# A change to a kernel

A Trainium2 kernel in Tile. Each change is traced through the code before it is run; then its result is given, and at the end why.

## The inputs

From the reference program:

~~~python
D_MODEL = 2048
BATCH = 1
SEQ = 512
DEPTH = 2
N_META = 16
CHUNK = 128
SUB = 16
EPS = 1e-6
RET_HEADS = 8
RET_DK = 128
RET_DV = 256
RET_QK = RET_HEADS * RET_DK
RET_W = RET_HEADS * RET_DV
ROPE_BASE = 10000.0
S5_W = 1024
S5_GH = 16
S5_G = S5_W // S5_GH
S5_P = 64
DT_MIN = 1e-3
DT_MAX = 1e-1
GLA_HEADS = 4
GLA_DK = 256
GLA_DV = 512
GLA_QK = GLA_HEADS * GLA_DK
GLA_W = GLA_HEADS * GLA_DV
GLA_RANK = 16
GLA_TAU = 16.0
IN_AB = 2 * RET_QK + 2 * RET_W + 2 * S5_W
OUT_AB = RET_W + S5_W
IN_C = 2 * GLA_QK + 2 * GLA_W + GLA_RANK
N_EVEN = (DEPTH + 1) // 2
N_ODD = DEPTH // 2
kernel_name = "hybrid_retention_s5_gla_meta"
_drawn_inputs = setup_inputs
def setup_inputs(seed: int = 0) -> dict:
    key = jax.random.key(seed)
    ks = jax.random.split(key, 24)
    f32 = jnp.float32
    def nrm(k, shape, scale):
        return jax.random.normal(k, shape, f32) * scale
    return {
        "x": nrm(ks[0], (BATCH, SEQ, D_MODEL), 1.0),
        "meta": nrm(ks[1], (N_META, D_MODEL), 1.0),
        "norm_ab_w": 1.0 + nrm(ks[2], (N_EVEN, D_MODEL), 0.02),
        "w_in_ab": nrm(ks[3], (N_EVEN, D_MODEL, IN_AB), D_MODEL ** -0.5),
        "ret_norm_w": 1.0 + nrm(ks[4], (N_EVEN, RET_W), 0.02),
        "s5_lam_re": -0.5 + nrm(ks[5], (N_EVEN, S5_G, S5_P), 0.01),
        "s5_lam_im": math.pi * jnp.arange(S5_P, dtype=f32) + nrm(ks[6], (N_EVEN, S5_G, S5_P), 0.01),
        "s5_log_dt": jax.random.uniform(ks[7], (N_EVEN, S5_G), f32, math.log(DT_MIN), math.log(DT_MAX)),
        "s5_b_re": nrm(ks[8], (N_EVEN, S5_G, S5_P, S5_GH), (2 * S5_GH) ** -0.5),
        "s5_b_im": nrm(ks[9], (N_EVEN, S5_G, S5_P, S5_GH), (2 * S5_GH) ** -0.5),
        "s5_c_re": nrm(ks[10], (N_EVEN, S5_G, S5_GH, S5_P), S5_P ** -0.5),
        "s5_c_im": nrm(ks[11], (N_EVEN, S5_G, S5_GH, S5_P), S5_P ** -0.5),
        "s5_d": nrm(ks[12], (N_EVEN, S5_W), 1.0),
        "s5_w_glu": nrm(ks[13], (N_EVEN, S5_W, S5_W), S5_W ** -0.5),
        "w_out_ab": nrm(ks[14], (N_EVEN, OUT_AB, D_MODEL), OUT_AB ** -0.5),
        "norm_c_w": 1.0 + nrm(ks[15], (N_ODD, D_MODEL), 0.02),
        "w_in_c": nrm(ks[16], (N_ODD, D_MODEL, IN_C), D_MODEL ** -0.5),
        "gla_w_gate": nrm(ks[17], (N_ODD, GLA_RANK, GLA_QK), GLA_RANK ** -0.5),
        "gla_b_gate": nrm(ks[18], (N_ODD, GLA_QK), 0.1),
        "gla_norm_w": 1.0 + nrm(ks[19], (N_ODD, GLA_W), 0.02),
        "w_out_c": nrm(ks[20], (N_ODD, GLA_W, D_MODEL), GLA_W ** -0.5),
        "final_norm_w": 1.0 + nrm(ks[21], (D_MODEL,), 0.02),
    }
def setup_inputs(seed=0):
    import zlib
    import numpy as np
    out = dict(_drawn_inputs(seed))
    spreads = {}
    factors = {'ret_norm_w': 5.05,
     's5_lam_re': 64.0,
     's5_lam_im': 38.4,
     's5_log_dt': 38.736,
     's5_b_re': 54.208,
     's5_b_im': 53.624,
     's5_c_re': 54.256,
     's5_c_im': 54.384,
     'norm_c_w': 2.833,
     'gla_b_gate': 2.754,
     'gla_norm_w': 18.443,
     'final_norm_w': 7.649}
    for name, (base, spread) in spreads.items():
        noise = np.random.default_rng([zlib.crc32(name.encode()), seed]).standard_normal(out[name].shape)
        drawn = base * np.exp(spread * noise) if base else spread * noise
        out[name] = __import__('jax').numpy.asarray(drawn.astype(out[name].dtype))
    for name, factor in factors.items():
        out[name] = (out[name] * factor).astype(out[name].dtype)
    return out
~~~

## The kernel

This version passes the check below. Parts that the changes do not touch are left out, as marked.

~~~python
import math
from contextlib import ExitStack
import numpy as np
import concourse.bass as bass
import concourse.tile as tile
from concourse import mybir
from concourse._compat import with_exitstack
F32 = mybir.dt.float32
F32R = mybir.dt.float32r
I32 = mybir.dt.int32
AF = mybir.ActivationFunctionType
ALU = mybir.AluOpType
AX = mybir.AxisListType
PSUM = bass.MemoryType.PSUM
DRAM = bass.MemoryType.DRAM
P = 128
D = 2048
KT = D // P
META = 16
SEQ = 512
L = META + SEQ
HALF = L // 2
NCH = SEQ // P
EPS = 1e-6
RH, RDK, RDV = 8, 128, 256
GH, GDK, GDV = 4, 256, 512
NG, GC, NP = 64, 16, 64
T = 8
NC8 = L // T
NPAIR = NG // 2
C_Q, C_K, C_V, C_ZA, C_U, C_ZB = 0, 1024, 2048, 4096, 6144, 7168
D_Q, D_K, D_V, D_Z, D_G = 0, 1024, 2048, 4096, 6144
GR = 16
MAGIC = 12582912.0
# ... lines 35 to 48 left out
    kdec = np.exp(lg[None, :] * (P - 1.0 - i[:, None])) * sc
# ... lines 50 to 66 left out
def tile_hybrid(ctx: ExitStack, tc: tile.TileContext, d: dict, out: bass.AP, dbg=None):
    nc = tc.nc
    V, A, PE, G = nc.vector, nc.scalar, nc.tensor, nc.gpsimd
# ... lines 70 to 72 left out
    cpool = es(tc.tile_pool(name="cpool", bufs=1, side="left"))
    wpool = es(tc.tile_pool(name="wpool", bufs=3, side="left"))
    xpool = es(tc.tile_pool(name="xpool", bufs=1, side="left"))
    dpool = es(tc.tile_pool(name="dpool", bufs=1, space=DRAM))
    psm = es(tc.tile_pool(name="psm", bufs=2, space=PSUM))
    psx = es(tc.tile_pool(name="psx", bufs=4, space=PSUM))
    def mx(name):
        return psx.tile([P, 512], F32, name=name, tag="mx")
    def tap(key, src, row0=None, n=None):
        if dbg is not None and key in dbg:
            dst = dbg[key]
            dma(dst if row0 is None else dst[row0:row0 + n], src)
    cst = cpool.tile([P, P + GC], F32, name="cst")
    ident = cst[:, :P]
    hmask = cst[:, P:P + GC]
    NV = 64
    voff = {}
    wv0 = cpool.tile([P, KT], F32, name="wv0")
    wv = cpool.tile([P, NV], F32, name="wv")
    def vec(nm, k):
        if nm == "norm_ab_w":
            return wv0[:, k:k + 1]
        return wv[:, voff[nm] + k:voff[nm] + k + 1]
    rb = cpool.tile([P, L], F32, name="rb")
    zcol = cpool.tile([P, 1], F32, name="zcol")
    V.memset(zcol, 0.0)
    def rsqrt(pool, ms, shape, np_, tag):
        v = pool.tile(shape, F32, name="rs_v", tag=tag + "v")
        V.tensor_scalar(v[:np_], ms, EPS, None, op0=ALU.add)
        y = pool.tile(shape, F32, name="rs_y", tag=tag + "y", bufs=2)
        V.tensor_scalar(y.bitcast(I32)[:np_], v.bitcast(I32)[:np_], -0.5, 1597463007.0, op0=ALU.mult, op1=ALU.add)
        for _ in range(3):
            t = pool.tile(shape, F32, name="rs_t", tag=tag + "t")
            V.scalar_tensor_tensor(t[:np_], y[:np_], -0.5, y[:np_], op0=ALU.mult, op1=ALU.mult)
            V.tensor_tensor(t[:np_], t[:np_], v[:np_], op=ALU.mult)
            y2 = pool.tile(shape, F32, name="rs_y", tag=tag + "y", bufs=2)
# ... lines 109 to 111 left out
    WPRI = 3000
    def panel_steps(res, wsrc, row0, col, xs, tok0=0, x0=None):
        nk = len(xs)
        x0 = tok0 if x0 is None else x0
        at = psm.tile([P, 2, 512], F32, name="acc", tag="mm")
# ... lines 117 to 122 left out
        CK = 4
        def load(kc):
            with tc.high_priority(offset=WPRI):
                wr = wpool.tile([P, CK, P], F32, name="wr")
                r = row0 + kc * CK * P
                dma(wr, wsrc[r:r + CK * P, col:col + P].rearrange("(k p) m -> p k m", p=P))
                wh = wpool.tile([P, CK, P], F32R, name="wh")
                wl = wpool.tile([P, CK, P], F32R, name="wl")
                A.copy(wh, wr)
                V.tensor_tensor(wl, wr, wh.bitcast(F32), op=ALU.subtract)
            return wh, wl
# ... lines 134 to 143 left out
        res.append(acc)
    def panel(*a, **kw):
        res = []
        for _ in panel_steps(res, *a, **kw):
            pass
        return res[0]
    def panel_pair(a, b):
        res = [], []
        for _ in zip(panel_steps(res[0], *a), panel_steps(res[1], *b), strict=True):
            pass
        return res[0][0], res[1][0]
    def early():
        return tc.high_priority(offset=WPRI)
    def halves(ap):
        return ap.rearrange("p (a b) -> p a b", a=2)
    xhl = [(xpool.tile([P, L], F32R, name=f"xh{k}"), xpool.tile([P, L], F32R, name=f"xl{k}")) for k in range(KT)]
    xT_d = dpool.tile([KT, P, L], F32, name="xT_d")
    NB = 6
    TB = L // NB
    r0a_cm = tc.tile_pool(name="r0a", bufs=1, side="right")
    r0a = r0a_cm.__enter__()
    cst0 = r0a.tile([P, 2 * L + RH * P + 3 * RH + P], F32, name="cst0")
# ... lines 166 to 169 left out
    kinv, kdec, kdecm = (cst0[:, o0 + j * RH:o0 + (j + 1) * RH] for j in range(3))
    causal = cst0[:, o0 + 3 * RH:o0 + 3 * RH + P]
    p0_cm = tc.tile_pool(name="p0", bufs=1, side="left")
    p0 = p0_cm.__enter__()
    vrow0 = p0.tile([KT, P], F32, name="vrow0")
    A.dma_start(vrow0, d["norm_ab_w"].rearrange("o (k p) -> (o k) p", p=P))
    vrows = p0.tile([NV, P], F32, name="vrows")
# ... lines 177 to 180 left out
        src = d[nm]
# ... lines 182 to 186 left out
    xt = [p0.tile([TB, D], F32, name="xt", tag="xt", bufs=6) for t in range(NB)]
    NS = 2
    with tc.high_priority(offset=10 * WPRI):
# ... lines 190 to 202 left out
    ssq = cpool.tile([TB, NB], F32, name="ssq")
    for k in range(KT):
        for hf in range(2):
# ... lines 206 to 213 left out
            raw = p0.tile([P, HALF], F32, name="raw", tag="raw", bufs=8)
# ... lines 215 to 222 left out
    for t in range(NB):
        junk = p0.tile([TB, D], F32, name="junk", tag="junk", bufs=2)
# ... lines 225 to 231 left out
    for t in range(NB):
        rsb = p0.tile([TB, P], F32, name="rsb", tag="rsb", bufs=2)
# ... lines 234 to 238 left out
    s5p_cm = tc.tile_pool(name="s5p", bufs=1, side="left")
    s5p = s5p_cm.__enter__()
    s5a_cm = tc.tile_pool(name="s5a", bufs=1, side="left")
# ... lines 242 to 247 left out
    u_d = dpool.tile([NG * GC, T, NC8], F32, name="u_d")
    k_d = dpool.tile([8, P, 8, T * GC], F32, name="k_d")
    y_d = dpool.tile([8, P, 8, NC8], F32, name="y_d")
    ca_d = dpool.tile([8, 2, NP, 2, 4, T * GC], F32, name="ca_d")
    x_d = dpool.tile([8, 2, NP, 2, 4, NC8], F32, name="x_d")
    yg_d = dpool.tile([8, P, L], F32, name="yg_d")
    U = s5a.tile([P, NG, NC8], F32, name="U")
    St = s5a.tile([P, 2, NPAIR, NC8], F32, name="St")
    def u_out(m, acc):
        ut = r0a.tile([P, T, NC8], F32, name="ut", tag="vf", bufs=3)
# ... lines 258 to 271 left out
    sb_cm = tc.tile_pool(name="sb", bufs=1, side="right")
    sb = sb_cm.__enter__()
    af = sb.tile([P, 4, NPAIR], F32, name="af")
    pw = sb.tile([P, T + 1, 2, NPAIR], F32, name="pw")
    A2 = s5p.tile([P, 2, 2, NPAIR], F32, name="A2")
    bb = [sb.tile([P, NPAIR, GC], F32, name=f"bb{j}") for j in range(2)]
    CT = [sb.tile([P, NPAIR, GC], F32, name=f"CT{j}") for j in range(2)]
    NQ = 32
    cnt = [0]
    def sm(shape=None, dt=F32):
        cnt[0] += 1
        return sd.tile(shape or [NQ, P], dt, name="z", tag="z", bufs=12)
    sd_cm = tc.tile_pool(name="sd", bufs=1, side="right")
    sd = sd_cm.__enter__()
    lr = sd.tile([NQ, P], F32, name="lr")
    li = sd.tile([NQ, P], F32, name="li")
    ld = sd.tile([NQ, 2], F32, name="ld")
    dma(lr, d["s5_lam_re"][0].rearrange("(r g) p -> r (g p)", g=2))
    dma(li, d["s5_lam_im"][0].rearrange("(r g) p -> r (g p)", g=2))
    dma(ld, d["s5_log_dt"][0].rearrange("(r g) -> r g", g=2))
    def ts(o, i, s1, s2, op0, op1=None):
        if op1 is None:
            V.tensor_scalar(o, i, s1, None, op0=op0)
        else:
            V.tensor_scalar(o, i, s1, s2, op0=op0, op1=op1)
    def tt(o, a, b, op):
        V.tensor_tensor(o, a, b, op=op)
    def stt(o, a, s, b, op0, op1):
        V.scalar_tensor_tensor(o, a, s, b, op0=op0, op1=op1)
    def dexp(o, x, shape):
# ... lines 302 to 321 left out
    def v2(ap):
        return ap.rearrange("r (g p) -> r g p", g=2)
    mag, th = sd.tile([NQ, P], F32, name="mag"), sm()
# ... lines 325 to 327 left out
    tr = sd.tile([NQ, P], F32, name="tr")
# ... lines 329 to 336 left out
    sn, hs = sd.tile([NQ, P], F32, name="sn"), sd.tile([NQ, P], F32, name="hs")
    A.activation(sn, tr, AF.Sin)
    A.activation(hs, tr, AF.Sin, scale=0.5)
    abf = sd.tile([NQ, 4, P], F32, name="abf")
    are, aim, fre, fim = (abf[:, j, :] for j in range(4))
# ... lines 342 to 368 left out
    def cmul(dst, a, b, n):
        bb = [b[:, j:j + 1, :].to_broadcast([P, n, NPAIR]) if n > 1 else b[:, j:j + 1, :] for j in range(2)]
        for j in range(2):
            q = sd.tile([P, 4, NPAIR], F32, name="cm", tag="cm", bufs=2)[:, :n]
            tt(q, a[:, :, 1, :], bb[1 - j], ALU.mult)
            tt(dst[:, :, j, :], a[:, :, 0, :], bb[j], ALU.mult)
            tt(dst[:, :, j, :], dst[:, :, j, :], q, ALU.add if j else ALU.subtract)
# ... lines 376 to 382 left out
    bt = [sd.tile([P, NPAIR, GC], F32, name="bt", tag="tmp", bufs=3) for j in range(2)]
# ... lines 384 to 388 left out
    for j in range(2):
        q = sd.tile([P, NPAIR, GC], F32, name="bq", tag="tmp", bufs=3)
# ... lines 391 to 393 left out
    for j, nm in enumerate(("s5_c_re", "s5_c_im")):
        csrc = d[nm][0].rearrange("(m g) h p -> m (g h) p", g=8)
        for mg in range(2):
            cl = sd.tile([P, 4, 2, NP], F32, name="cl", tag="tmp", bufs=3)
# ... lines 398 to 406 left out
    s1_cm = tc.tile_pool(name="s1", bufs=1, side="right")
    s1 = s1_cm.__enter__()
    def pwv(j, ps_):
        v = pw[:, 0:T, j, ps_][:, ::-1, :]
        return v.rearrange("p n r -> p r n").unsqueeze(3).to_broadcast([P, 4, T, GC])
    PT = {}
    for b4 in range(8):
        ps_ = slice(b4 * 4, b4 * 4 + 4)
        for j in range(2):
            o = s1.tile([P, 4, T, GC], F32, name="p1", tag="big", bufs=3)
            q = s1.tile([P, 4, T, GC], F32, name="p1q", tag="tmp", bufs=1)
            bv = [bb[i][:, ps_, :].unsqueeze(2).to_broadcast([P, 4, T, GC]) for i in range(2)]
            tt(q, bv[1], pwv(1 - j, ps_), ALU.mult)
            tt(o, bv[0], pwv(j, ps_), ALU.mult)
            tt(o, o, q, ALU.add if j else ALU.subtract)
            pp = mx("pp")
            for r in range(4):
                PE.transpose(pp[:, r * P:(r + 1) * P], o[:, r].rearrange("p t h -> p (t h)"), ident)
            w = s1.tile([P, 4, P], F32, name="P1T", tag="P1T", bufs=16)
            A.copy(w, pp.rearrange("p (r q) -> p r q", r=4))
            PT[b4, j] = w
    for m in range(2, 8):
        u_out(m, panel(w_in, 0, C_U + m * P, xhl))
    sk_cm = tc.tile_pool(name="sk", bufs=1, side="right")
    sk = sk_cm.__enter__()
    zero = sk.tile([P, T * GC], F32, name="zero")
    V.memset(zero, 0.0)
    for b4 in range(8):
        dma(k_d[b4], zero.unsqueeze(1).to_broadcast([P, 8, T * GC]))
    bbD = [[sk.tile([P, 4, 2, GC], F32, name=f"bbD{i}{j}") for j in range(2)] for i in range(2)]
# ... lines 437 to 439 left out
    for b4 in range(8):
        ps_ = slice(b4 * 4, b4 * 4 + 4)
        CA = []
        for j in range(2):
            o = sk.tile([P, 4, T + 1, GC], F32, name="CA", tag="CA", bufs=3)
            q = sk.tile([P, 4, T + 1, GC], F32, name="CAq", tag="tmp", bufs=1)
# ... lines 446 to 450 left out
            if j == 0:
                tt(o, o, q, ALU.subtract)
            else:
                stt(o.rearrange("p r n h -> p (r n h)"), o.rearrange("p r n h -> p (r n h)"), -1.0,
                    q.rearrange("p r n h -> p (r n h)"), ALU.mult, ALU.subtract)
            for g in range(2):
                dma(ca_d[b4, j, :, g], o[g * NP:(g + 1) * NP, :, 1:, :].rearrange("p r n h -> p r (n h)"))
            CA.append(o)
        bd = bbD[b4 % 2]
        for j in range(2):
            for g in range(2):
                A.copy(bd[j][g * NP:(g + 1) * NP, :, g, :], bb[j][g * NP:(g + 1) * NP, ps_, :])
        pk = mx("pk")
        for r in range(4):
# ... lines 465 to 468 left out
        kt = sk.tile([P, T * GC], F32, name="kt", tag="kt", bufs=1)
        A.copy(kt, pk[:, :P])
        stt(kt[:, :GC], hmask, vec("s5_d", b4), pk[:, :GC], ALU.mult, ALU.add)
        for t in range(T):
            dma(k_d[b4, t * GC:(t + 1) * GC, :, t * GC:].rearrange("h g f -> g h f"), kt[:, :(T - t) * GC])
    for b4 in range(8):
        ps_ = slice(b4 * 4, b4 * 4 + 4)
        for j in range(2):
            po = mx("po")
            for r in range(4):
                for g in range(2):
                    PE.matmul(po[g * NP:(g + 1) * NP, r * NC8:(r + 1) * NC8], PT[b4, j][:, r, g * NP:(g + 1) * NP],
                              U[:, (b4 * 4 + r) * 2 + g, :], start=True, stop=True)
            A.copy(St[:, j, ps_, :], po[:, :4 * NC8].rearrange("p (r c) -> p r c", r=4))
    sk_cm.__exit__(None, None, None)
    s1_cm.__exit__(None, None, None)
    sb_cm.__exit__(None, None, None)
    r0b_cm = tc.tile_pool(name="r0b", bufs=1, side="right")
    r0b = r0b_cm.__enter__()
    for c in range(1, NC8 - 1):
        prev = St[:, :, :, c - 1]
        q1 = s5p.tile([P, 2, NPAIR], F32, name="sc1", tag="sc", bufs=4)
        q2 = s5p.tile([P, 2, NPAIR], F32, name="sc2", tag="sc", bufs=4)
# ... lines 492 to 495 left out
    s2_cm = tc.tile_pool(name="s2", bufs=1, side="right")
    s2 = s2_cm.__enter__()
    NP3 = 3
    def state_out(b4):
        ps_ = slice(b4 * 4, b4 * 4 + 4)
        for j in range(2):
            dmab(x_d[b4, j].rearrange("p g r c -> g p (r c)"), St[:, j, ps_, :].rearrange("p r c -> p (r c)"))
    s5_in = {}
    def s5_load(b4):
        p3 = s2.tile([P, 8, T * GC], F32, name="p3", tag="p3", bufs=NP3)
        ca = s2.tile([P, 2, 4, T * GC], F32, name="ca", tag="ca", bufs=NP3)
        dma(p3, k_d[b4])
        dma(ca, ca_d[b4].rearrange("j p g r f -> (j p) g r f"))
        s5_in[b4] = p3, ca
    def s5_out(b4):
        if b4 == 0:
            for b in range(2):
                state_out(b)
        p3, ca = s5_in.pop(b4)
        xs = s2.tile([P, 2, 4, NC8], F32, name="xs", tag="xs", bufs=NP3)
        dmab(xs, x_d[b4].rearrange("j p g r c -> (j p) g r c"))
        if b4 < 6:
            state_out(b4 + 2)
        Y = s2.tile([P, 8, NC8], F32, name="Y", tag="Y", bufs=2)
        py = [mx("py0"), mx("py1")]
        for r in range(4):
            for g in range(2):
                hs = (slice(0, 64), slice(64, P))
                for ms in hs:
                    PE.matmul(py[g][ms, r * NC8:(r + 1) * NC8], p3[:, 2 * r + g, ms],
                              U[:, (b4 * 4 + r) * 2 + g, :], start=True, stop=False)
                for ms in hs:
                    PE.matmul(py[g][ms, r * NC8 + 1:(r + 1) * NC8], ca[:, g, r, ms],
                              xs[:, g, r, :NC8 - 1], start=False, stop=True)
        for g in range(2):
            A.copy(Y.rearrange("p (r g) c -> p r g c", g=2)[:, :, g, :],
                   py[g][:, :4 * NC8].rearrange("p (r c) -> p r c", r=4))
        dmab(y_d[b4], Y)
        if b4 + NP3 < 8:
            s5_load(b4 + NP3)
    def out_proj_panel(wsrc, row0, os, m, tok0=0):
        acc = panel(wsrc, row0, m * P, os, tok0=tok0, x0=0)
        hv = halves(h[m][:, tok0:])
        with early():
            tt(hv, acc, hv, ALU.add)
    def out_proj(wsrc, row0, os, tok0=0, after=None):
        for m in range(KT):
            out_proj_panel(wsrc, row0, os, m, tok0)
            if after is not None:
                after(m)
    def split(pool, src, n, tag, bufs, scale=None):
        oh = pool.tile([P, n], F32R, name="oh", tag=tag + "h", bufs=bufs)
        ol = pool.tile([P, n], F32R, name="ol", tag=tag + "l", bufs=bufs)
        A.copy(oh, src)
        tt(ol, src, oh.bitcast(F32), ALU.subtract)
        return oh, ol
    S0, S1, S2 = (slice(j * 32, j * 32 + META) for j in range(3))
    SK = 64 + META
    def stacked(pool, name, n):
        t = pool.tile([SK, n], F32R, name=name)
        V.tensor_copy(t, zcol[:SK].to_broadcast([SK, n]))
        return t
    def stack_a(t, src, scale=None):
        for rows in (S0, S1):
            if scale is None:
                A.copy(t[rows], src)
            else:
                A.activation(t[rows], src, AF.Copy, scale=scale)
        if scale is None:
            tt(t[S2], src, t.bitcast(F32)[S0], ALU.subtract)
        else:
            stt(t[S2], src, scale, t.bitcast(F32)[S0], ALU.mult, ALU.subtract)
    def stack_b(t, src):
        for rows in (S0, S2):
            A.copy(t[rows], src)
        tt(t[S1], src, t.bitcast(F32)[S0], ALU.subtract)
    NF0, NF1 = 3, 7
    def s5_gelu():
        for m in range(8):
            yt = fpool.tile([P, T, NC8], F32, name="yt", tag="f", bufs=NF0)
            for t in range(T):
                dma(yt[:, t, :], y_d[m, t * GC:(t + 1) * GC].rearrange("h g c -> g h c"))
            yg = fpool.tile([P, L], F32, name="yg", tag="f", bufs=NF0)
            A.activation(yg.rearrange("p (c t) -> p c t", t=T), yt.rearrange("p t c -> p c t"), AF.Gelu_apprx_tanh)
            dma(yg_d[m], yg)
    def rope(col, decay=None):
        acc = panel(w_in, 0, col, xhl)
        q = r0a.tile([P, L], F32, name="q", tag="qk", bufs=4)
        sw = r0a.tile([P, L], F32, name="sw", tag="vf", bufs=3)
        with early():
            A.copy(halves(sw)[0:64], acc[64:128])
            A.copy(halves(sw)[64:128], acc[0:64])
            tt(halves(q), acc, halves(ropc), ALU.mult)
        tt(sw, sw, rops, ALU.mult)
        tt(q, q, sw, ALU.add)
        if decay is not None:
            tt(q[:, :META], q[:, :META], decay[:, :META], ALU.mult)
            qc = q[:, META:].rearrange("p (c i) -> p c i", c=NCH)
            tt(qc, qc, decay.unsqueeze(1).to_broadcast([P, NCH, P]), ALU.mult)
        return q
    def toks(c):
        return slice(META + c * P, META + (c + 1) * P)
    lg = np.log1p(-np.exp2(-5.0 - np.arange(RH)))
    def ret_panels(hd, order="kqvvzz", after=lambda n: None):
        vtm = vtm3
        res, sz, nv = {}, [], 0
        for n, what in enumerate(order):
            if what == "k":
                res[what] = rope(C_K + hd * RDK)
            elif what == "q":
                res[what] = rope(C_Q + hd * RDK, qdec[:, hd, :])
            elif what == "v":
                if nv == 0:
                    vt = r0b.tile([P, NCH, RDV], F32, name="vt", tag="vt", bufs=1)
                fs = slice(nv * P, (nv + 1) * P)
                acc = panel(w_in, 0, C_V + hd * RDV + nv * P, xhl)
                vf = r0a.tile([P, L], F32, name="vf", tag="vf", bufs=3)
                with early():
                    tt(halves(vf), acc, rbh, ALU.mult)
                pt = mx("pvt")
                for c in range(NCH):
                    PE.transpose(pt[:, c * P:(c + 1) * P], vf[:, toks(c)], ident)
                A.copy(vt[:, :, fs], pt.rearrange("p (c f) -> p c f", c=NCH))
                pm = mx("pvm")
                PE.transpose(pm[:META, :P], vf[:, :META], ident)
                stack_b(vtm[:, fs], pm[:META, :P])
                nv += 1
            else:
                acc = panel(w_in, 0, C_ZA + hd * RDV + len(sz) * P, xhl)
                z = r0b.tile([P, L], F32, name="sz", tag="sz", bufs=4)
                with early():
                    tt(halves(z), acc, rbh, ALU.mult)
                A.activation(z, z, AF.Silu)
                sz.append(z)
            after(n)
        return res["k"], res["q"], vt, vtm, sz
    def ret_mix(hd, k_, q_, vt, vtm, sz):
        kw = r0b.tile([P, NCH - 1, P], F32, name="kw", tag="kw", bufs=1)
        pt = mx("pkt")
        for c in range(NCH - 1):
            PE.transpose(pt[:, c * P:(c + 1) * P], k_[:, toks(c)], ident)
        PE.transpose(pt[:META, 3 * P:4 * P], k_[:, :META], ident)
        A.activation(kw, pt[:, :3 * P].rearrange("p (c f) -> p c f", c=3), AF.Copy, scale=kdec[:, hd:hd + 1])
        stack_a(kwm3, pt[:META, 3 * P:], kdecm[:META, hd:hd + 1])
        st = r0b.tile([P, NCH, P], F32, name="st", tag="st", bufs=2)
        stm = r0b.tile([META, META], F32, name="stm", tag="stm", bufs=1)
        pt = mx("ps")
        for c in range(NCH):
            PE.matmul(pt[:, c * P:(c + 1) * P], k_[:, toks(c)], q_[:, toks(c)], start=True, stop=True)
        stt(st, pt.rearrange("p (c i) -> p c i", c=NCH), kinv[:, hd:hd + 1],
            causal.unsqueeze(1).to_broadcast([P, NCH, P]), ALU.mult, ALU.mult)
        pt = mx("psm")
        PE.matmul(pt[:META, :META], k_[:, :META], q_[:, :META], start=True, stop=True)
        stt(stm, pt[:META, :META], kinv[:META, hd:hd + 1], causal[:META, :META], ALU.mult, ALU.mult)
        stack_a(stm3, stm)
        on = r0b.tile([P, NCH, RDV], F32, name="on", tag="on", bufs=1)
        onm = r0b.tile([META, RDV], F32, name="onm", tag="onm", bufs=1)
        sq = r0b.tile([P, NCH + 1], F32, name="sq", tag="sq", bufs=2)
        V.memset(sq[:, NCH:], 0.0)
        po = mx("pom")
        PE.matmul(po[:META, :RDV], stm3, vtm, start=True, stop=True)
        A.copy(onm, po[:META, :RDV])
        S = None
        for c in range(NCH):
            pkv = mx("pkv")
            if c == 0:
                PE.matmul(pkv[:, :RDV], kwm3, vtm, start=True, stop=True)
            else:
                PE.matmul(pkv[:, :RDV], kw[:, c - 1, :], vt[:, c - 1, :], start=True, stop=True)
            S2 = r0b.tile([P, RDV], F32, name="S", tag="S", bufs=2)
            if c == 0:
                A.copy(S2, pkv[:, :RDV])
            else:
                stt(S2, S, float(np.exp(lg[hd] * P)), pkv[:, :RDV], ALU.mult, ALU.add)
            S = S2
            po = mx("po")
            PE.matmul(po[:, :RDV], st[:, c, :], vt[:, c, :], start=True, stop=False)
            PE.matmul(po[:, :RDV], q_[:, toks(c)], S, start=False, stop=True)
            A.copy(on[:, c, :], po[:, :RDV])
        jk = r0b.tile([P, RDV], F32, name="jk", tag="jk", bufs=1)
        for c in range(NCH):
            A.activation(jk, on[:, c, :], AF.Square, accum_out=sq[:, c:c + 1])
        A.activation(jk[:META], onm, AF.Square, accum_out=sq[:META, NCH:])
        ts(sq, sq, 1.0 / RDV, None, ALU.mult)
        rs = rsqrt(r0b, sq, [P, NCH + 1], P, "rs1")
        for c in range(NCH):
            ts(on[:, c, :], on[:, c, :], rs[:, c:c + 1], None, ALU.mult)
        ts(onm, onm, rs[:META, NCH:], None, ALU.mult)
        return on, onm, sz
    def ret_fin(hd, O, on, onm, sz):
        for j in range(2):
            pt, pm = mx("pot"), mx("pom2")
            for c in range(NCH):
                PE.transpose(pt[:, c * P:(c + 1) * P], on[:, c, j * P:(j + 1) * P], ident)
            PE.transpose(pm[:, :META], onm[:, j * P:(j + 1) * P], ident[:META, :META])
            of = r0a.tile([P, L], F32, name="of", tag="vf", bufs=3)
            w_ = vec("ret_norm_w", hd * 2 + j)
            stt(of[:, META:], pt, w_, sz[j][:, META:], ALU.mult, ALU.mult)
            stt(of[:, :META], pm[:, :META], w_, sz[j][:, :META], ALU.mult, ALU.mult)
            tap("oaT", of, (hd * 2 + j) * P, P)
            O.append(split(opool, of, L, "O", 4))
    kwm3, stm3 = stacked(r0b, "kwm3", P), stacked(r0b, "stm3", META)
    vtm3 = stacked(r0b, "vtm3", RDV)
    p_0 = ret_panels(0)
    with early():
        m_0 = ret_mix(0, *p_0)
    for b4 in range(NP3):
        s5_load(b4)
    steps = {4: (0, 1, 2), 5: (3, 4, 5, 6, 7)}
    p_1 = ret_panels(1, "zkqzvv", lambda n: [s5_out(b4) for b4 in steps.get(n, ())])
    s2_cm.__exit__(None, None, None)
    s5a_cm.__exit__(None, None, None)
    s5p_cm.__exit__(None, None, None)
    if dbg is not None and "y_d" in dbg:
        dma(dbg["y_d"], y_d[:, :, :, :])
    hpool = es(tc.tile_pool(name="hpool", bufs=1, side="left"))
    h = []
    for k in range(KT):
        t = hpool.tile([P, L], F32, name=f"h{k}")
        dma(t, xT_d[k])
        h.append(t)
    opool_cm = tc.tile_pool(name="opool", bufs=1, side="left")
    opool = opool_cm.__enter__()
    fpool_cm = tc.tile_pool(name="fpool", bufs=1, side="left")
    fpool = fpool_cm.__enter__()
    O = []
    cur = p_1
    for hd in range(1, RH):
        def before(n):
            if n == 0:
                if hd == 1:
                    ret_fin(0, O, *m_0)
                before.mixed = ret_mix(hd, *cur)
            elif n == 1:
                ret_fin(hd, O, *before.mixed)
        if hd < RH - 1:
# ... lines 732 to 736 left out
        if hd % 2 == 1 and hd < RH - 1:
            out_proj(w_out, (hd - 1) * RDV, O)
            O = []
        if hd == 2:
            s5_gelu()
    pend = (w_out, (RH - 2) * RDV, O)
    fpool_cm.__exit__(None, None, None)
    r0b_cm.__exit__(None, None, None)
    r0a_cm.__exit__(None, None, None)
    r1p_cm = tc.tile_pool(name="r1p", bufs=1, side="right", reuse_waits="tile")
    r1p = r1p_cm.__enter__()
    fpool_cm = tc.tile_pool(name="fpool2", bufs=1, side="left", reuse_waits="tile")
    fpool = fpool_cm.__enter__()
    yhl = []
    for m in range(8):
        yg = fpool.tile([P, L], F32, name="yg", tag="f", bufs=NF1)
        dma(yg, yg_d[m])
        yhl.append(split(r1p, yg, L, "y", 8))
    def glu(grp):
        res = []
        for m4 in range(4):
            m = grp * 4 + m4
            acc = panel(w_in, 0, C_ZB + m * P, xhl)
            z = fpool.tile([P, L], F32, name="zb", tag="f", bufs=NF1)
            with early():
                tt(halves(z), acc, rbh, ALU.mult)
            A.activation(z, z, AF.Silu)
            res.append(z)
        for m4 in range(4):
            m = grp * 4 + m4
            z = res[m4]
            acc = panel(d["s5_w_glu"][0], 0, m * P, yhl)
            sg = fpool.tile([P, L], F32, name="sg", tag="f", bufs=NF1)
# ... lines 770 to 779 left out
    O = [split(opool, z, L, "O", 4) for z in ob]
    ob = glu(1)
    out_proj(w_out, RDV * RH, O)
    O = [split(r1p, z, L, "O", 4) for z in ob]
    sqa = hpool.tile([P, L], F32, name="sqa")
    GM = 32 + GR
    wgc = []
    wr = fpool.tile([P, L], F32, name="wr", tag="f", bufs=NF1)[:, :KT * GR].rearrange("p (k m) -> p k m", k=KT)
    dma(wr, d["w_in_c"][0, :, D_G:D_G + GR].rearrange("(k p) m -> p k m", p=P))
    for q in range(2):
        w = fpool.tile([P, L], F32, name="wgc", tag="f", bufs=NF1).bitcast(F32R)
        w = w[:, :8 * GM].rearrange("p (k m) -> p k m", k=8)
        wq = wr[:, q * 8:(q + 1) * 8, :]
        V.tensor_copy(w[:, :, GR:32], zcol.unsqueeze(2).to_broadcast([P, 8, 32 - GR]))
        A.copy(w[:, :, :GR], wq)
        tt(w[:, :, 32:], wq, w.bitcast(F32)[:, :, :GR], ALU.subtract)
        wgc.append(w)
    def finish(m):
        xh, xl = xhl[m]
        w_ = vec("norm_c_w", m)
        A.activation(xh, h[m], AF.Copy, scale=w_)
        stt(xl, h[m], w_, xh.bitcast(F32), ALU.mult, ALU.subtract)
        if m == 0:
            A.activation(sqa, h[m], AF.Square)
        else:
            s = fpool.tile([P, L], F32, name="s", tag="f", bufs=NF1)
            A.activation(s, h[m], AF.Square)
            (G if m < KT - 2 else V).tensor_tensor(sqa, sqa, s, op=ALU.add)
        tap("h1T", h[m], m * P, P)
    out_proj(w_out, 2048 + 512, O, after=finish)
    r1p_cm.__exit__(None, None, None)
    if dbg is not None and dbg.get("stop") == "l0":
        return
    w_in = d["w_in_c"][0]
    w_out = d["w_out_c"][0]
    glow = stacked(hpool, "glow", L)
    one = hpool.tile([P, 1], F32, name="one")
    V.memset(one, 1.0)
    accg = psm.tile([P, 2, 512], F32, name="accg", tag="mm")
    for k in range(KT):
        for xi, x in enumerate(xhl[k]):
            for hf in range(2):
                PE.matmul(accg[:GM, hf, :HALF], wgc[k // 8][:, k % 8, :], x[:, hf * HALF:(hf + 1) * HALF],
                          start=(k + xi == 0), stop=(k == KT - 1 and xi == 1))
    accg = accg[:, :, :HALF]
    fpool_cm.__exit__(None, None, None)
    opool_cm.__exit__(None, None, None)
    pq = mx("pq")
    sq = hpool.tile([P, NCH + 1], F32, name="sq1")
    V.memset(sq, 0.0)
    for c in range(NCH):
        PE.matmul(pq[:, c:c + 1], sqa[:, toks(c)], one, start=True, stop=True)
    PE.matmul(pq[:META, NCH:NCH + 1], sqa[:, :META], one, start=True, stop=True)
    ts(sq[:, :NCH], pq[:, :NCH], 1.0 / D, None, ALU.mult)
    ts(sq[:META, NCH:], pq[:META, NCH:NCH + 1], 1.0 / D, None, ALU.mult)
    rs = rsqrt(hpool, sq, [P, NCH + 1], P, "rs2")
    gz_cm = tc.tile_pool(name="gz", bufs=1, side="right", reuse_waits="tile")
    gz = gz_cm.__enter__()
    rsb = gz.tile([P, NCH + 1, P], F32, name="rsb")
    V.tensor_copy(rsb, rs.unsqueeze(2).to_broadcast([P, NCH + 1, P]))
    pr, prm = mx("pr"), mx("prm")
    for c in range(NCH):
        PE.matmul(pr[:, c * P:(c + 1) * P], rsb[:, c, :], ident, start=True, stop=True)
    PE.matmul(prm[:, :META], rsb[:META, NCH, :], ident[:META, :META], start=True, stop=True)
    A.copy(rb[:, META:], pr)
    A.copy(rb[:, :META], prm[:, :META])
    g_ = gz.tile([GR, L], F32, name="g_")
    A.copy(halves(g_), accg[32:32 + GR])
    tt(halves(g_), accg[:GR], halves(g_), ALU.add)
    tt(g_, g_, rb[:GR], ALU.mult)
    stack_b(glow, g_)
    gz_cm.__exit__(None, None, None)
    gp = es(tc.tile_pool(name="gp", bufs=1, side="right", reuse_waits="tile"))
    NL, NT = 7, 7
    cst1 = gp.tile([P, NL * 64 + P], F32, name="cst1")
# ... lines 855 to 857 left out
    def gt(name, tag, bufs, shape=None):
        return gp.tile(shape or [P, L], F32, name=name, tag=tag, bufs=bufs)
# ... lines 860 to 863 left out
    def last_weights(f4):
        for k in range(4):
            tag, bufs = (("q", 2), ("S", 2))[k % 2]
            wr = gt("wr", tag, bufs, [P, 512])
            r = (GH - 1) * GDV + k * P
            dma(wr, w_out[r:r + P, f4 * 512:(f4 + 1) * 512])
            wh, wl = (t[:, :512] for t in xhl[f4 * 4 + k])
            A.copy(wh, wr)
            tt(wl, wr, wh.bitcast(F32), ALU.subtract)
            w3[f4].append((wh, wl))
    def last_norm():
        for f4, (tag, bufs) in enumerate((("k", 2), ("k", 2), ("b", 2), ("b", 2))):
            wb.append(gt("wb", tag, bufs))
            dma(wb[f4][:, :512], d["final_norm_w"][f4 * 512:(f4 + 1) * 512].unsqueeze(0).to_broadcast([P, 512]))
    def turn_group(f4):
        pts = []
        for c in range(NCH):
            pt = mx("pf")
            for f in range(4):
                PE.transpose(pt[:, f * P:(f + 1) * P], h[f4 * 4 + f][:, toks(c)], ident)
            pts.append(pt)
        for c in range(NCH):
            if c % 2:
                V.tensor_copy(h[f4 * 4 + c][:, :512], pts[c])
            else:
                A.copy(h[f4 * 4 + c][:, :512], pts[c])
    def evac(parts, src):
        if len(parts) == 1:
            A.copy(parts[0], src)
        else:
            A.copy(parts[0].bitcast(F32R), src)
            tt(parts[1].bitcast(F32R), src, parts[0], ALU.subtract)
    def products(o, pairs):
        todo = []
        for a, b in pairs:
            if len(a) == 1:
                todo.append((a[0], b[0]))
            else:
                (ah, al), (bh, bl) = ([t.bitcast(F32R) for t in x] for x in (a, b))
                todo += [(ah, bh), (ah, bl), (al, bh)]
        for n, (a, b) in enumerate(todo):
            PE.matmul(o, a, b, start=(n == 0), stop=(n == len(todo) - 1))
    def gate(hd, on, zs):
        O = []
        for j in range(4):
            pt = mx("pot")
            for c in range(NCH):
                PE.transpose(pt[:, c * P:(c + 1) * P], on[c][:, j * P:(j + 1) * P], ident)
            of = gt("of", "tmp", NT, [P, SEQ])
            stt(of, pt, vec("gla_norm_w", hd * 4 + j), zs[j], ALU.mult, ALU.mult)
            tap("ogT", of, (hd * 4 + j) * P, P)
            if hd < GH - 1:
                if j == 0:
                    ohl = [gt("o_", tag, 1, [P, NCH, GDV]) for tag in ("Oh", "Ol")]
                oh, ol = (t[:, j, :].bitcast(F32R) for t in ohl)
            else:
                if j == 0:
                    o4 = gt("o4", "vt", 1, [P, NCH, GDV])
                tag, bufs = (("S", 2), ("q", 2))[j // 2]
                oh, ol = o4[:, j, :].bitcast(F32R), gt("o_", tag, bufs, [P, SEQ]).bitcast(F32R)
            A.copy(oh, of)
            tt(ol, of, oh.bitcast(F32), ALU.subtract)
            O.append((oh, ol))
        return O
    def gate_weights(hd):
        wr = gt("wr", "tmp", NT)[:GR, :GDK]
        dma(wr, d["gla_w_gate"][0, :, hd * GDK:(hd + 1) * GDK])
        stack_a(wg, wr)
    done = None
    gate_weights(0)
    for hd in range(GH):
        bs = []
        for j in range(2):
# ... lines 937 to 940 left out
            for hf in range(2):
                sl = slice(hf * HALF, (hf + 1) * HALF)
                PE.matmul(px[hf][:, :HALF], wg[:, j * P:(j + 1) * P], glow[:, sl], start=True, stop=True)
                A.activation(e[:, sl], px[hf][:, :HALF], AF.Abs, bias=vec("gla_b_gate", f))
                ts(la[:, sl], px[hf][:, :HALF], vec("gla_b_gate", f), 0.0, ALU.add, ALU.min)
            A.activation(e, e, AF.Exp, scale=-1.0)
            A.activation(e, e, AF.Ln, bias=1.0)
            tt(la, la, e, ALU.subtract)
            b = gt("b", "b", 2)
            for lo, hi in [(0, META)] + [(META + c * P, META + (c + 1) * P) for c in range(NCH)]:
                V.tensor_tensor_scan(b[:, lo:hi], one.to_broadcast([P, hi - lo]), la[:, lo:hi], 0.0,
                                     op0=ALU.mult, op1=ALU.add)
            bs.append((b, la))
        if hd < GH - 1:
            gate_weights(hd + 1)
        ks, qs = [], []
        odd = []
        for j in range(2):
            acc = panel(w_in, 0, D_K + hd * GDK + j * P, xhl)
            k_ = gt("k", "k", 2)
            with early():
                tt(halves(k_), acc, rbh, ALU.mult)
            ks.append(k_)
        for j in range(2):
            acc = panel(w_in, 0, D_Q + hd * GDK + j * P, xhl, tok0=META)
            q_ = gt("q", "q", 2, [P, SEQ])
            with early():
                stt(halves(q_), acc, 1.0 / 16, rbm, ALU.mult, ALU.mult)
            qs.append(q_)
        if done is not None:
            O = gate(*done)
        st = gt("st", "st", 1, [P, SEQ])
        G.memset(st, 0.0)
        pd, p1 = mx("pd"), mx("p1")
        for j in range(2):
            b, la = bs[j]
            qo = gt("qo", "qh", 2, [P, SEQ])[:, :SEQ // 2]
            ev = lambda ap: ap[:, META:].rearrange("p (n two) -> p n two", two=2)[:, :, 1]
            A.activation(qo, ev(la), AF.Exp, scale=1.0 / 16)
            tt(qo, qo, qs[j].rearrange("p (n two) -> p n two", two=2)[:, :, 1], ALU.mult)
            odd.append(qo)
        for c in range(NCH):
            for j in range(2):
                PE.matmul(pd[:, c * P:(c + 1) * P], ks[j][:, toks(c)], qs[j][:, c * P:(c + 1) * P],
                          start=(j == 0), stop=(j == 1))
        for c in range(NCH):
            for j in range(2):
                for r in (0, 64):
                    PE.matmul(p1[r:r + 64, c * 64:(c + 1) * 64], ks[j][:, META + c * P + r:META + c * P + r + 64],
                              odd[j][:, c * 64:(c + 1) * 64], start=(j == 0), stop=(j == 1))
        stv = st.rearrange("p (c i) -> p c i", c=NCH)
        V.copy_predicated(stv, dmask.unsqueeze(1).to_broadcast([P, NCH, P]), pd.rearrange("p (c i) -> p c i", c=NCH))
        def place(sz, lv, ps):
            nb = 64 // sz
            n = 64 if sz == 64 else P
            o = st[:n].rearrange("p (c b two s) -> p c b two s", c=NCH, two=2, s=sz)[:, :, :, 1, :]
            m_ = lmask[lv][:n].rearrange("p (b s) -> p b s", s=sz).unsqueeze(1).to_broadcast([n, NCH, nb, sz])
            V.copy_predicated(o, m_, ps[:n, :NCH * 64].rearrange("p (c b s) -> p c b s", c=NCH, s=sz))
        place(1, NL - 1, p1)
        for lv, sz in enumerate((64, 32, 16, 8, 4, 2)):
            NBk = SEQ // (2 * sz)
            kh, qh = [], []
            for j in range(2):
                b = bs[j][0][:, META:].rearrange("p (n two s) -> p n two s", two=2, s=sz)
                ref = b[:, :, 0, sz - 1].unsqueeze(2).to_broadcast([P, NBk, sz])
                e = gt("E", "tmp", NT, [P, SEQ])
                ev_ = e.rearrange("p (n two s) -> p n two s", two=2, s=sz)
                tt(ev_[:, :, 0, :], ref, b[:, :, 0, :], ALU.subtract)
                tt(ev_[:, :, 1, :], b[:, :, 1, :], ref, ALU.subtract)
                A.activation(e, e, AF.Exp, scale=1.0 / 16)
                q_ = gt("qh", "qh", 2, [P, SEQ])[:, :SEQ // 2]
                tt(q_.rearrange("p (n s) -> p n s", s=sz), ev_[:, :, 1, :],
                   qs[j].rearrange("p (n two s) -> p n two s", two=2, s=sz)[:, :, 1, :], ALU.mult)
# ... lines 1014 to 1023 left out
        parts = 2 if hd < GH - 1 else 1
        kwt = [gt("kwt", f"kwt{i}", 1, [P, NCH - 1, GDK]) for i in range(parts)]
        decs = []
        NK = META + (NCH - 1) * P
# ... lines 1028 to 1050 left out
        vt = [gt("vt", tag, 1, [P, NCH, GDV]) for tag in (("Oh", "Ol") if parts == 2 else ("vt",))]
# ... lines 1052 to 1081 left out
        S = []
# ... lines 1083 to 1091 left out
        on = []
# ... lines 1093 to 1153 left out
_INS = ["x", "meta", "norm_ab_w", "w_in_ab", "ret_norm_w", "s5_lam_re", "s5_lam_im", "s5_log_dt",
        "s5_b_re", "s5_b_im", "s5_c_re", "s5_c_im", "s5_d", "s5_w_glu", "w_out_ab",
        "norm_c_w", "w_in_c", "gla_w_gate", "gla_b_gate", "gla_norm_w", "w_out_c", "final_norm_w"]
def kernel(**inputs):
# ... lines 1158 to 1163 left out
    for name, a in data.items():
        arrays[f"in_{name}_dram"] = a
        args[name] = nc.dram_tensor(f"in_{name}_dram", a.shape, mybir.dt.from_np(a.dtype), kind="ExternalInput").ap()
    out = nc.dram_tensor("out_dram", (1, SEQ, D), F32, kind="ExternalOutput").ap()
# ... lines 1168 to 1172 left out
~~~

## The check

Each version is built for the chip and then run in the instruction-level simulator with its race detector on. The run must end, and the outputs must be finite and agree with the reference within bounds. A version can fail by a data race, a semaphore race, a deadlock, NaN or inf, wrong values, a read of memory that it has not written, or a refusal by the build. The simulator fills memory that was never written with NaN and refuses most reads of bytes that still belong to an earlier tile. Tile gives a tile its slot at its first write; tiles of one tag take their slots in the order in which the code first writes them, while other ready work may be reordered; a deadlock over slots is found when the kernel is built.

## Change 1, to the kernel above

~~~diff
--- before.py
+++ after.py
@@ -516,7 +516,7 @@
         dmab(xs, x_d[b4].rearrange("j p g r c -> (j p) g r c"))
         if b4 < 6:
             state_out(b4 + 2)
-        Y = s2.tile([P, 8, NC8], F32, name="Y", tag="Y", bufs=2)
+        Y = s2.tile([P, 8, NC8], F32, name="Y", tag="Y", bufs=1)
         py = [mx("py0"), mx("py1")]
         for r in range(4):
             for g in range(2):
@@ -569,13 +569,33 @@
         for rows in (S0, S2):
             A.copy(t[rows], src)
         tt(t[S1], src, t.bitcast(F32)[S0], ALU.subtract)
-    NF0, NF1 = 3, 7
+    def evac(parts, src, scale=None):
+        hi = parts[0].bitcast(F32R) if len(parts) == 2 else parts[0]
+        if scale is None:
+            A.copy(hi, src)
+        else:
+            A.activation(hi, src, AF.Copy, scale=scale)
+        if len(parts) == 2 and scale is None:
+            tt(parts[1].bitcast(F32R), src, parts[0], ALU.subtract)
+        elif len(parts) == 2:
+            stt(parts[1].bitcast(F32R), src, scale, parts[0], ALU.mult, ALU.subtract)
+    def products(o, pairs):
+        todo = []
+        for a, b in pairs:
+            if len(a) == 1:
+                todo.append((a[0], b[0]))
+            else:
+                (ah, al), (bh, bl) = ([t.bitcast(F32R) for t in x] for x in (a, b))
+                todo += [(ah, bh), (ah, bl), (al, bh)]
+        for n, (a, b) in enumerate(todo):
+            PE.matmul(o, a, b, start=(n == 0), stop=(n == len(todo) - 1))
+    NF0, NF1 = 1, 7
     def s5_gelu():
         for m in range(8):
             yt = fpool.tile([P, T, NC8], F32, name="yt", tag="f", bufs=NF0)
             for t in range(T):
                 dma(yt[:, t, :], y_d[m, t * GC:(t + 1) * GC].rearrange("h g c -> g h c"))
-            yg = fpool.tile([P, L], F32, name="yg", tag="f", bufs=NF0)
+            yg = r0a.tile([P, L], F32, name="yg", tag="vf", bufs=3)
             A.activation(yg.rearrange("p (c t) -> p c t", t=T), yt.rearrange("p t c -> p c t"), AF.Gelu_apprx_tanh)
             dma(yg_d[m], yg)
     def rope(col, decay=None):
@@ -606,7 +626,7 @@
                 res[what] = rope(C_Q + hd * RDK, qdec[:, hd, :])
             elif what == "v":
                 if nv == 0:
-                    vt = r0b.tile([P, NCH, RDV], F32, name="vt", tag="vt", bufs=1)
+                    vt = [r0b.tile([P, NCH, RDV], F32, name="vt", tag=f"vt{i}", bufs=1) for i in range(2 if hd else 1)]
                 fs = slice(nv * P, (nv + 1) * P)
                 acc = panel(w_in, 0, C_V + hd * RDV + nv * P, xhl)
                 vf = r0a.tile([P, L], F32, name="vf", tag="vf", bufs=3)
@@ -615,7 +635,7 @@
                 pt = mx("pvt")
                 for c in range(NCH):
                     PE.transpose(pt[:, c * P:(c + 1) * P], vf[:, toks(c)], ident)
-                A.copy(vt[:, :, fs], pt.rearrange("p (c f) -> p c f", c=NCH))
+                evac([t[:, :, fs] for t in vt], pt.rearrange("p (c f) -> p c f", c=NCH))
                 pm = mx("pvm")
                 PE.transpose(pm[:META, :P], vf[:, :META], ident)
                 stack_b(vtm[:, fs], pm[:META, :P])
@@ -630,20 +650,29 @@
             after(n)
         return res["k"], res["q"], vt, vtm, sz
     def ret_mix(hd, k_, q_, vt, vtm, sz):
-        kw = r0b.tile([P, NCH - 1, P], F32, name="kw", tag="kw", bufs=1)
+        kw = [r0b.tile([P, NCH - 1, P], F32, name="kw", tag="kw", bufs=1)]
+        if hd:
+            kw.append(r0c.tile([P, NCH - 1, P], F32, name="kw", tag="kw", bufs=1))
         pt = mx("pkt")
         for c in range(NCH - 1):
             PE.transpose(pt[:, c * P:(c + 1) * P], k_[:, toks(c)], ident)
         PE.transpose(pt[:META, 3 * P:4 * P], k_[:, :META], ident)
-        A.activation(kw, pt[:, :3 * P].rearrange("p (c f) -> p c f", c=3), AF.Copy, scale=kdec[:, hd:hd + 1])
+        evac(kw, pt[:, :3 * P].rearrange("p (c f) -> p c f", c=3), kdec[:, hd:hd + 1])
         stack_a(kwm3, pt[:META, 3 * P:], kdecm[:META, hd:hd + 1])
-        st = r0b.tile([P, NCH, P], F32, name="st", tag="st", bufs=2)
+        st = r0b.tile([P, NCH, P], F32, name="st", tag="st", bufs=1)
+        sts, qs = [st], [q_[:, META:]]
+        if hd:
+            sts = [r0c.tile([P, NCH, P], F32, name="st_", tag=f"st{i}", bufs=1) for i in range(2)]
+            qs = [r0c.tile([P, SEQ], F32, name="q_", tag=f"q{i}", bufs=1) for i in range(2)]
+            evac(qs, q_[:, META:])
         stm = r0b.tile([META, META], F32, name="stm", tag="stm", bufs=1)
         pt = mx("ps")
         for c in range(NCH):
             PE.matmul(pt[:, c * P:(c + 1) * P], k_[:, toks(c)], q_[:, toks(c)], start=True, stop=True)
         stt(st, pt.rearrange("p (c i) -> p c i", c=NCH), kinv[:, hd:hd + 1],
             causal.unsqueeze(1).to_broadcast([P, NCH, P]), ALU.mult, ALU.mult)
+        if hd:
+            evac(sts, st)
         pt = mx("psm")
         PE.matmul(pt[:META, :META], k_[:, :META], q_[:, :META], start=True, stop=True)
         stt(stm, pt[:META, :META], kinv[:META, hd:hd + 1], causal[:META, :META], ALU.mult, ALU.mult)
@@ -661,16 +690,20 @@
             if c == 0:
                 PE.matmul(pkv[:, :RDV], kwm3, vtm, start=True, stop=True)
             else:
-                PE.matmul(pkv[:, :RDV], kw[:, c - 1, :], vt[:, c - 1, :], start=True, stop=True)
+                products(pkv[:, :RDV], [([t[:, c - 1, :] for t in kw], [t[:, c - 1, :] for t in vt])])
             S2 = r0b.tile([P, RDV], F32, name="S", tag="S", bufs=2)
             if c == 0:
                 A.copy(S2, pkv[:, :RDV])
             else:
                 stt(S2, S, float(np.exp(lg[hd] * P)), pkv[:, :RDV], ALU.mult, ALU.add)
             S = S2
+            Ss = [S]
+            if hd:
+                Ss = [r0c.tile([P, RDV], F32, name="S_", tag=f"S{i}", bufs=1) for i in range(2)]
+                evac(Ss, S)
             po = mx("po")
-            PE.matmul(po[:, :RDV], st[:, c, :], vt[:, c, :], start=True, stop=False)
-            PE.matmul(po[:, :RDV], q_[:, toks(c)], S, start=False, stop=True)
+            products(po[:, :RDV], [([t[:, c, :] for t in sts], [t[:, c, :] for t in vt]),
+                                   ([t[:, c * P:(c + 1) * P] for t in qs], Ss)])
             A.copy(on[:, c, :], po[:, :RDV])
         jk = r0b.tile([P, RDV], F32, name="jk", tag="jk", bufs=1)
         for c in range(NCH):
@@ -704,6 +737,8 @@
     steps = {4: (0, 1, 2), 5: (3, 4, 5, 6, 7)}
     p_1 = ret_panels(1, "zkqzvv", lambda n: [s5_out(b4) for b4 in steps.get(n, ())])
     s2_cm.__exit__(None, None, None)
+    r0c_cm = tc.tile_pool(name="r0c", bufs=1, side="right", reuse_waits="tile")
+    r0c = r0c_cm.__enter__()
     s5a_cm.__exit__(None, None, None)
     s5p_cm.__exit__(None, None, None)
     if dbg is not None and "y_d" in dbg:
@@ -741,6 +776,7 @@
             s5_gelu()
     pend = (w_out, (RH - 2) * RDV, O)
     fpool_cm.__exit__(None, None, None)
+    r0c_cm.__exit__(None, None, None)
     r0b_cm.__exit__(None, None, None)
     r0a_cm.__exit__(None, None, None)
     r1p_cm = tc.tile_pool(name="r1p", bufs=1, side="right", reuse_waits="tile")
@@ -887,22 +923,6 @@
                 V.tensor_copy(h[f4 * 4 + c][:, :512], pts[c])
             else:
                 A.copy(h[f4 * 4 + c][:, :512], pts[c])
-    def evac(parts, src):
-        if len(parts) == 1:
-            A.copy(parts[0], src)
-        else:
-            A.copy(parts[0].bitcast(F32R), src)
-            tt(parts[1].bitcast(F32R), src, parts[0], ALU.subtract)
-    def products(o, pairs):
-        todo = []
-        for a, b in pairs:
-            if len(a) == 1:
-                todo.append((a[0], b[0]))
-            else:
-                (ah, al), (bh, bl) = ([t.bitcast(F32R) for t in x] for x in (a, b))
-                todo += [(ah, bh), (ah, bl), (al, bh)]
-        for n, (a, b) in enumerate(todo):
-            PE.matmul(o, a, b, start=(n == 0), stop=(n == len(todo) - 1))
     def gate(hd, on, zs):
         O = []
         for j in range(4):
~~~

### Trace

1. Hunks in order.
- `Y` in s2: tag "Y", bufs 2 to 1.
- `evac` (now with `scale`) and `products` move up from the later layer. `NF0` goes 3 to 1. The `yg` of `s5_gelu` moves from fpool tag "f" to r0a tag "vf", bufs=3.
- `vt` becomes a list with tags vt0/vt1, one part for head 0 and two after. It is filled by `evac`.
- `ret_mix`: `kw` gets a second part in r0c. `st` drops to bufs=1. `sts`, `qs` and `Ss` get pairs in r0c, and `products` replaces three matmuls.
- r0c opens on the right after s2 closes and closes before r0b.
- The old `evac` and `products` are removed.

2. Are names bound before use? `ret_mix(0, *p_0)` runs before `r0c` exists, but every `r0c.tile` stands under `if hd:`, so head 0 never reads it. `ret_mix(1)` runs inside `before(0)` in the head loop, after `r0c = r0c_cm.__enter__()`. `tt`, `stt` and `A` are bound above. Later callers of `evac(parts, src)` get `scale=None`: one part gives `A.copy`, two parts give the copy plus `tt`, as before.

3. Head 0 by hand. `vt` has one tile, `kw` one, `sts=[st]`, `qs=[q_[:, META:]]`, `Ss=[S]`. For c=0, `qs[0][:, 0:128]` is `q_[:, 16:144]`, which is `toks(0)`. For c=3 it is `q_[:, 400:528]`, which is `toks(3)`. In `products`, todo has two entries: n=0 start, n=1 stop, matching the old flags. `pkv` for c=1..3 has one entry with start and stop. Nothing changes in value.

4. Heads 1 to 7. `kw`, `vt`, `sts`, `qs` and `Ss` all have two parts, so the `len(a) == 1` branch is never mixed with a pair. `pkv` takes 3 matmuls with start at n=0 and stop at n=2. `po` takes 6, start at n=0 and stop at n=5, all on `po[:, :256]`, one bank, one group. No second start clears the written bits. `pkv` and `po` are separate mx tiles, one bank each. The c=0 branch still uses `kwm3` and `vtm3`.

5. Values. The high part is rounded to F32R. The low part is src minus high, or src*scale minus high for `kw`, where `evac` uses the same `kdec[:, hd:hd+1]` in both instructions. The sum ah*bh + ah*bl + al*bh drops only al*bl. The state recurrence stays on unsplit `S`: `stt(S2, S, ...)` reads S, not Ss. No precision fault shows; the retained terms are those `products` already uses in the next layer.

6. Operand legality. In `evac(kw, pt[...], scale)` VectorE reads one PSUM input (`src`), one SBUF tensor and a [P,1] pointer in SBUF, all starting at partition 0. For `vt`, src is PSUM and parts[0] SBUF. For `qs`, `sts` and `Ss` both inputs are SBUF at partition 0, the same quadrant, so the hang condition on differing quadrants does not arise. Matmul operands are both bitcast to F32R and were written through F32R bitcasts. `t[:, :, fs].bitcast(F32R)` keeps a 4-byte element, so strides stay.

7. Is everything read also written? `vt[i]`: nv=0 writes columns 0:128 and nv=1 writes 128:256, over all four chunks, both parts. `kw` parts are full [P,3,128]. `qs` covers 512 columns from `q_[:, 16:528]`. `sts` is full from `st`, `Ss` full from `S`. The matmuls first read `vt` in `ret_mix`, after all panels of that head.

8. Slots with bufs=1. For vt0, head 1's first write waits for head 0's last reader in `ret_mix(0)`, which stands before `ret_panels(1)` in the code. For later heads, does a v panel come before `ret_mix(hd)`? Those call lines are left out, but `before` mixes at n == 0, and the old single "vt" slot had the same need; the second tag is allocated at the same place, so it adds no new order. S0/S1 at c=1 wait for the po matmuls of c=0, earlier in the code. q0/q1/st0/st1 at head hd+1 wait for head hd's matmuls, also earlier. `st` with one slot: head 0's readers are the po matmuls of `ret_mix(0)`; from head 1 the readers end at `evac(sts, st)`. No cycle forms.

9. `Y` with one slot: b4=1's `A.copy(Y...)` waits for `dmab(y_d[0], Y)`, which depends only on b4=0's copies. py0 and py1 of b4=1 hold two of four mx banks meanwhile; the DMA needs none. Closed.

10. Could the "vf" tag cycle through `yg`? m=0: eight DMAs fill yt, the activation writes yg in a vf slot, the DMA to `yg_d[0]` frees it. Earlier vf holders are `sw`, `vf`, `of` and `ut`, each last read by instructions before `s5_gelu`. A later early `vf` may hold a PSUM acc while it waits for yg, yet yg waits only for the earlier vf holders, the y_d loads, the yt slot and ACT. m=1's yt waits for m=0's activation; m=7 is alike. Shapes are all [P, 528] fp32. No loop.

11. Space, s2 phase. vt1 adds 4096, st saves 2048, Y saves 8*66*4 = 2112. Net -64 bytes against a passing peak.

12. Space, head-loop phase, in bytes.
- cpool 3200, wpool 9*2048 = 18432, xpool 32*2112 = 67584.
- r0a: 8928 + 8448 + 6336 = 23712.
- r0b: 8192 + 8448 + 1536 + 2048 + 64 + 4096 + 1024 + 64 + 2048 + 1024 + 128 + 512 + 64 + 1024 = 30272.
- r0c: 1536 + 4096 + 4096 + 2048 = 11776.
- hpool: 33792 + 2112 + 2112 + 192 = 38208; opool 16896; fpool 2112.
The total is 212192. The Trainium skill gives 224 KiB less 16 KiB scratch, about 208 KiB, so only about 600 bytes remain. As a cross-check, the old s2 phase sums to 211616 by the same method, also under. Left-out lines could hold a small tile, so this is a thin margin.

13. Pool nesting. The right stack is r0a, r0b, s2, then r0c in place of s2 (11776 under 33024), so r0c fits while s5a and s5p are still open. The closing order r0c, r0b, r0a is last-in first-out. r0c lies over s2's tiles and opens with `reuse_waits="tile"`; the first write of each of its tiles must wait for the accesses to the s2 tiles on its own bytes.

14. Who takes r0c's bytes later? fpool2 ends at about 158976 from the left, while the right side began near 147232, so fpool2 and r0c overlap. fpool2 opens after r0c's exit with `reuse_waits="tile"`, and r0c's last readers are the matmuls of `ret_mix(7)`, before the exit. Does ret_mix(7) run before it? The call is left out, but r0b's tiles have the same lifetime and close at the same point.

15. Weighing. No certain fault was found. The tightest item is the margin of about 600 bytes of step 12, affected by unseen tiles. The riskiest new access is r0c's first write over s2's bytes, closed by `r0c_cm = tc.tile_pool(..., reuse_waits="tile")` standing after `s2_cm.__exit__`. The forecast is a pass, with a build refusal for space as the main alternative.

Verdict before the run: it passes the check (chance of passing: 82 in 100).

### Result

The version passed the check.

## Why change 1 passed

A near version deadlocked:

~~~text
DeadlockException: Deadlock detected!
Tile yg_7326 (needed by I-7327, InstActivation from kernel.py::599) is waiting for a slot of tag 'f' of pool 'fpool' (bufs=1); all of that tag's slots are held by yt_7317.
Tile acc_12705 (needed by I-12712, InstMatmult from kernel.py::141) is waiting for a slot of tag 'mm' of pool 'psm' (bufs=2); all of that tag's slots are held by acc_12457, acc_12581.
Tile wh_12798 (needed by I-12800, InstTensorCopy from kernel.py::131) is waiting for a slot of tag 'wh' (without tag= or offset=, a tile's tag is its name) of pool 'wpool' (bufs=3); all of that tag's slots are held by wh_12708, wh_12738, wh_12768.
[cut]
~~~

From that version to this one:

~~~diff
--- before.py
+++ after.py
@@ -596,5 +596,5 @@
             for t in range(T):
                 dma(yt[:, t, :], y_d[m, t * GC:(t + 1) * GC].rearrange("h g c -> g h c"))
-            yg = fpool.tile([P, L], F32, name="yg", tag="f", bufs=NF0)
+            yg = r0a.tile([P, L], F32, name="yg", tag="vf", bufs=3)
             A.activation(yg.rearrange("p (c t) -> p c t", t=T), yt.rearrange("p t c -> p c t"), AF.Gelu_apprx_tanh)
             dma(yg_d[m], yg)
~~~

The place most likely to break is `NF0, NF1 = 1, 7`. `yt` keeps the single slot of fpool's tag "f", and its last reader is the `A.activation` that also makes the first write of `yg`. A tile gets its slot at its first write, and a slot is freed only after its last access. If both tiles shared that one slot, the activation would wait for a slot that only the activation itself can free.

The near version did exactly that. Its message has `yg_7326`, needed by I-7327 (InstActivation), waiting on tag 'f' (bufs=1), held by `yt_7317`. The waits on 'mm' and 'wh' are likely downstream; the shown part does not link them.

The line `yg = r0a.tile([P, L], F32, name="yg", tag="vf", bufs=3)` removes the cycle. The activation holds `yt` in fpool and takes `yg` from another ring. Earlier "vf" tiles (`sw`, `vf`, `of`, `ut`) have their last readers before `s5_gelu` in the code. Each `yg` is freed by `dma(yg_d[m], yg)`. The next `yt` waits only for the activation. In the kernel before the change, `NF0` of 3 left room for both tiles.

The deciding rule, slot at first write with `bufs` slots per tag, comes from the stated Tile behaviour, and the message confirms it.

On a chip. No chip run of this version is shown, and a pass in the simulator leaves that open.

The trace in hindsight. The forecast was right. Step 10 decided it: it followed `yt`, the activation, `yg` in "vf" and the DMA that frees it. It did not spell out that, with `NF0` at 1, the old placement would make one instruction both hold and need the slot.

The recount gives 212192 bytes, a margin of about 600, and 211616 for the old s2 phase.

Steps 8 and 14 rested on the left-out calls in the head loop, and step 12 on unseen tiles. The pass settles that no slot cycle forms, that the pools fit, and that the bytes taken over by `r0c` and `fpool2` raise no fault in the simulator.

To carry over. When a tag's `bufs` is cut to 1, look for an instruction that reads one tile of the tag and makes the first write of another. Such a pair needs two slots or two tags.
